# A change to a kernel

A Trainium2 kernel in Tile for eight cores. Each change is traced through the code before it is run; then its result is given, and at the end why.

## The inputs

From the reference program:

~~~python
D_MODEL = 2048
BATCH = 1
SEQ = 512
DEPTH = 1
RET_HEADS = 8
RET_QK_DIM = 128
RET_V_DIM = 128
RET_QK_WIDTH = RET_HEADS * RET_QK_DIM
RET_WIDTH = RET_HEADS * RET_V_DIM
CONV_WIDTH = D_MODEL // 2
CONV_GROUPS = 8
CONV_K = 3
CHUNK = 128
N_BRANCH = 2
ROPE_BASE = 10000.0
EPS = 1e-6
COL_SIZES = (RET_QK_WIDTH, RET_QK_WIDTH, RET_WIDTH, RET_WIDTH,
             CONV_WIDTH, CONV_WIDTH, CONV_WIDTH, CONV_WIDTH,
             N_BRANCH * D_MODEL)
COL_SPLITS = tuple(int(c) for c in np.cumsum(COL_SIZES)[:-1])
IN_COLS = int(sum(COL_SIZES))
BRANCH_WIDTH = RET_WIDTH
kernel_name = "hybrid_retention_shortconv_gated_block"
_drawn_inputs = setup_float32
def setup_float32(seed: int = 0) -> dict:
    key = jax.random.key(0)
    ks = jax.random.split(key, 12)
    f32 = jnp.float32
    x = jax.random.normal(ks[0], (BATCH, SEQ, D_MODEL), f32)
    norm_gain = 1.0 + 0.02 * jax.random.normal(ks[1], (DEPTH, D_MODEL), f32)
    w_in = jax.random.normal(ks[2], (DEPTH, D_MODEL, IN_COLS), f32) * D_MODEL ** -0.5
    base_logit = jnp.log(2.0 ** (5.0 + jnp.arange(RET_HEADS, dtype=f32)) - 1.0)
    decay_logit_fwd = base_logit[None] + 0.1 * jax.random.normal(ks[3], (DEPTH, RET_HEADS), f32)
    decay_logit_bwd = base_logit[None] + 0.1 * jax.random.normal(ks[4], (DEPTH, RET_HEADS), f32)
    ret_gn_gain = 1.0 + 0.02 * jax.random.normal(ks[5], (DEPTH, RET_WIDTH), f32)
    conv_w = jax.random.normal(ks[6], (DEPTH, CONV_K, CONV_WIDTH), f32) * CONV_K ** -0.5
    w_branch = jax.random.normal(ks[7], (DEPTH, N_BRANCH, BRANCH_WIDTH, D_MODEL), f32) * BRANCH_WIDTH ** -0.5
    w_out = jax.random.normal(ks[8], (DEPTH, D_MODEL, D_MODEL), f32) * D_MODEL ** -0.5
    final_gain = 1.0 + 0.02 * jax.random.normal(ks[9], (D_MODEL,), f32)
    return {"x": x, "norm_gain": norm_gain, "w_in": w_in,
            "decay_logit_fwd": decay_logit_fwd, "decay_logit_bwd": decay_logit_bwd,
            "ret_gn_gain": ret_gn_gain, "conv_w": conv_w, "w_branch": w_branch,
            "w_out": w_out, "final_gain": final_gain}
def setup_float32(seed=0):
    import zlib
    import numpy as np
    out = dict(_drawn_inputs(seed))
    spreads = {}
    factors = {'norm_gain': 3.16, 'ret_gn_gain': 8.0, 'final_gain': 2.784}
    for name, (base, spread) in spreads.items():
        noise = np.random.default_rng([zlib.crc32(name.encode()), seed]).standard_normal(out[name].shape)
        drawn = base * np.exp(spread * noise) if base else spread * noise
        out[name] = __import__('jax').numpy.asarray(drawn.astype(out[name].dtype))
    for name, factor in factors.items():
        out[name] = (out[name] * factor).astype(out[name].dtype)
    return out
def setup_inputs():
    return {k: jnp.asarray(v).astype(jnp.bfloat16) for k, v in setup_float32(0).items()}
~~~

## The kernel

This version passes the check below.

~~~python
import numpy as np
from concourse import bass, mybir
from concourse.libnrt import PhysicalAddress
from concourse.masks import make_identity
from concourse.replica_groups import get_dma_mask_from_physical, logical_to_physical_core_id
F32 = mybir.dt.float32
BF16 = mybir.dt.bfloat16
ACT = mybir.ActivationFunctionType
OP = mybir.AluOpType
AX = mybir.AxisListType
ENG = mybir.EngineType
S = 512
D = 2048
NK = 16
EPS = 1e-6
SET_LN_EXP = "natural_log_exp_and_others"
SET_TANH = "exp_and_others"
LOCAL = [0, 1, 8, 9, 2, 10]
SHARED = [3, 4, 5, 6, 7, 11, 12, 13, 14, 15]
KORDER = LOCAL + SHARED
TA = 384
TB = S - TA
def input_shard_spec():
    return {}
def _rope_tables():
    pos = np.arange(S, dtype=np.float32)
    inv = (np.float32(10000.0) ** (-np.arange(0, 128, 2, dtype=np.float32) / 128)).astype(np.float32)
    ang = inv[:, None] * pos[None, :]
    cos, sin = np.cos(ang), np.sin(ang)
    return (
        np.concatenate([cos, cos], 0).astype(np.float32),
        np.concatenate([-sin, sin], 0).astype(np.float32),
    )
def kernel(tc, ins, outs):
    nc = tc.nc
    out = outs[0]
    pid = nc.partition_id()
    groups = [list(range(8))]
    x, w_in = ins["x"], ins["w_in"]
    cos_np, sin_np = _rope_tables()
    cos_d = nc.inline_tensor(cos_np, name="rope_cos")
    sin_d = nc.inline_tensor(sin_np, name="rope_sin")
    mm = nc.tensor.matmul
    act = nc.scalar.activation
    tt = nc.vector.tensor_tensor
    ts = nc.vector.tensor_scalar
    stt = nc.vector.scalar_tensor_tensor
    with (
        tc.sbuf_pool(name="big", bufs=1) as big,
        tc.sbuf_pool(name="wk", bufs=1) as wk,
        tc.psum_pool(name="ps", bufs=1) as ps,
    ):
        xs = [big.tile([128, 4, 256], BF16, name=f"xs{i}") for i in range(3)]
        rows = big.tile([128, 1024], BF16, name="rows")
        hL = {k: big.tile([128, S], BF16, name=f"hL{k}") for k in LOCAL}
        hs_own = big.tile([128, 10, 64], BF16, name="hs_own")
        hs_all = big.tile([128, 8, 10, 64], BF16, name="hs_all")
        rb_own = big.tile([128, 64], F32, name="rb_own")
        rb_all = big.tile([128, 8, 64], F32, name="rb_all")
        wA = [big.tile([128, 6, 128], BF16, name=f"wA{k}") for k in range(NK)]
        wB = [big.tile([128, 4, 2, 128], BF16, name=f"wB{k}") for k in range(4)]
        wm = [big.tile([128, 4, 2, 256], BF16, name=f"wm{k}", tag=f"wm{k}") for k in range(4)]
        wbr = [big.tile([128, 8, 256], BF16, name=f"wbr{i}") for i in range(2)]
        wo = big.tile([128, NK, 256], BF16, name="wo")
        br_all = [big.tile([128, 8, S], BF16, name=f"br_all{i}") for i in range(2)]
        mg_all = [big.tile([128, 8, 2, n], BF16, name=f"mg_all{i}") for i, n in enumerate((TA, TB))]
        fin_all = [big.tile([128, 8, 136], F32, name=f"fin_all{i}") for i in range(4)]
        xc = big.tile([128, 4, 256], BF16, name="xc")
        rb = rb_all[:].rearrange("p r t -> p (r t)")
        def b16(nm, n=S, tag=None):
            return wk.tile([128, n], BF16, name=nm, tag=tag or nm)
        def f32(nm, n=S, tag=None):
            return wk.tile([128, n], F32, name=nm, tag=tag or nm)
        bank_n = [0]
        def bank(i, dt=F32, n=S):
            bank_n[0] += 1
            return ps.tile([128, n], dt, name=f"b{i}_{bank_n[0]}", tag=f"b{i}")
        ident = b16("ident", 128)
        make_identity(nc, ident[:])
        for t in range(4):
            (nc.gpsimd if t == 3 else nc.vector).memset(fin_all[t][:], 0.0)
        shared = [rb_all, hs_all, *br_all, *mg_all, *fin_all]
        with (
            tc.collective(replica_groups=groups, shared_outs=[t[:] for t in shared], sems=10) as cc,
            tc.manual_schedule(engines={ENG.PE, ENG.Activation, ENG.DVE, ENG.Pool, ENG.SP}),
        ):
            def bcast(i, dst, src, pattern):
                inc = cc.remote_dma_broadcast_einops(dst[:], src[:], remote_sem=cc.sems[i], repeat=pattern)
                cc.wait_inc(cc.sems[i], inc, acquire=[dst[:]])
            def send_to_rank0(i, dst, src):
                for arm in tc.SwitchCoreId([ENG.Pool], n=128):
                    rank = arm.logical % 8
                    to = logical_to_physical_core_id(arm.logical - rank, arm.node_id_4)
                    pa = PhysicalAddress.from_phys(to)
                    mask = get_dma_mask_from_physical(arm.pa.phys, to)
                    use = sum(1 << e for e in [e for e in range(16) if mask >> e & 1][:8])
                    cc.remote_dma(
                        dst[:, rank, :],
                        src[:],
                        remote_sem=cc.sems[i],
                        pid=pa.pnc,
                        routing_id=pa.rid,
                        dma_engine_mask=use,
                    )
                    if rank == 0:
                        cc.wait_inc(cc.sems[i], 64, acquire=[dst[:]])
            gsm = wk.tile([16, 128], BF16, name="gsm")
            csm = wk.tile([4, 128], BF16, name="csm")
            def load_strip(i, c0, eng):
                eng.dma_start(out=xs[i][:], in_=x[0, :, c0 : c0 + 256].rearrange("(b p) d -> p b d", p=128))
            def load_wA(k, eng):
                r = w_in[0, k * 128 : (k + 1) * 128, 0:8192].rearrange("p (j c) -> p j c", j=8)
                eng.dma_start(out=wA[k][:], in_=r[:, 0:6, bass.ds(pid * 128, 128)])
            def load_wB(q, eng):
                r = w_in[0, q * 512 : (q + 1) * 512, 0:8192].rearrange("(k p) (j c) -> p k j c", p=128, j=8)
                for g in range(2):
                    eng.dma_start(out=wB[q][:, :, g, :], in_=r[:, :, 6 + g, bass.ds(pid * 128, 128)])
            load_strip(0, 0, nc.sync)
            nc.scalar.dma_start(out=gsm[:], in_=ins["norm_gain"][0, :].rearrange("(k p) -> k p", p=128))
            load_strip(1, 1024, nc.sync)
            load_wA(0, nc.scalar)
            for h in range(2):
                nc.scalar.dma_start(
                    out=rows[h * 64 : (h + 1) * 64, :], in_=x[0, bass.ds(pid * 64, 64), h * 1024 : (h + 1) * 1024]
                )
            load_wA(1, nc.sync)
            load_wA(8, nc.sync)
            for h in range(2):
                nc.sync.dma_start(
                    out=xs[2][:, :, h * 128 : (h + 1) * 128],
                    in_=x[0, :, h * 1024 + 256 : h * 1024 + 384].rearrange("(b p) d -> p b d", p=128),
                )
            for k in (9, 2, 10):
                load_wA(k, nc.sync)
            lgt = wk.tile([128, 2], BF16, name="lgt")
            for i, nm in enumerate(("decay_logit_fwd", "decay_logit_bwd")):
                nc.gpsimd.dma_start(out=lgt[:, i : i + 1], in_=ins[nm][0:1, bass.ds(pid, 1)].broadcast_to([128, 1]))
            nc.gpsimd.dma_start(out=csm[0:3, :], in_=ins["conv_w"][0, :, bass.ds(pid * 128, 128)])
            nc.gpsimd.dma_start(out=csm[3:4, :], in_=ins["ret_gn_gain"][:, bass.ds(pid * 128, 128)])
            onesf = f32("onesf", 128)
            nc.gpsimd.memset(onesf[:], 1.0)
            ones = b16("ones", 128)
            nc.gpsimd.memset(ones[:], 1.0)
            eps = f32("eps", 1)
            nc.gpsimd.memset(eps[:], EPS)
            ub = b16("ub", S + 2)
            nc.gpsimd.memset(ub[:, 0:1], 0.0)
            nc.gpsimd.memset(ub[:, S + 1 : S + 2], 0.0)
            diff = f32("diff", 896)
            nc.gpsimd.iota(diff[:], [[1, 896]], base=-384, channel_multiplier=-1, allow_small_or_imprecise_dtypes=True)
            nc.scalar.preload_act_table_set(SET_LN_EXP)
            i2 = f32("i2", 64)
            tt(i2[:], ident[:, 0:64], ident[:, 64:128], OP.add)
            perm = b16("perm", 128)
            nc.vector.tensor_copy(perm[:, 0:64], ident[:, 64:128])
            nc.vector.tensor_copy(perm[:, 64:128], ident[:, 0:64])
            accA = [bank(2 + i) for i in range(6)]
            gT = f32("gT", 16)
            cT = f32("cT", 4)
            def rhs_of(k, r0=0, r1=8):
                if k in hL:
                    return hL[k][:, r0 * 64 : r1 * 64]
                return hs_all[:, r0:r1, SHARED.index(k), :]
            def as_out(ap, k):
                return ap if k in hL else ap.rearrange("p (r t) -> p r t", t=64)
            def step_a(k):
                for i in range(6):
                    mm(
                        as_out(accA[i][:], k),
                        wA[k][:, i, :],
                        rhs_of(k),
                        start=k == KORDER[0],
                        stop=k == KORDER[-1],
                    )
            tpn = [0]
            def transp(k):
                si, off = {0: (0, 0), 1: (0, 128), 8: (1, 0), 9: (1, 128), 2: (2, 0), 10: (2, 128)}[k]
                tp = bank(tpn[0] % 2, BF16)
                tpn[0] += 1
                for b in range(4):
                    nc.tensor.transpose(tp[:, b * 128 : (b + 1) * 128], xs[si][:, b, off : off + 128], ident[:])
                ts(hL[k][:], tp[:], gT[:, k : k + 1], None, OP.mult)
            pt = bank(0, BF16, 16)
            nc.tensor.transpose(pt[:], gsm[:], ident[0:16, 0:16])
            tpn[0] += 1
            nc.vector.tensor_copy(gT[:], pt[:])
            transp(0)
            transp(1)
            step_a(0)
            sp = bank(tpn[0] % 2, BF16, 640)
            tpn[0] += 1
            for i in range(5):
                nc.tensor.transpose(sp[:, i * 128 : (i + 1) * 128], rows[:, (3 + i) * 128 : (4 + i) * 128], ident[:])
            spv = sp[:].rearrange("p (i h t) -> p i h t", i=5, h=2)
            for h in range(2):
                tt(
                    hs_own[:, h * 5 : (h + 1) * 5, :],
                    spv[:, :, h, :],
                    gT[:, h * 8 + 3 : h * 8 + 8].unsqueeze(2).broadcast_to([128, 5, 64]),
                    OP.mult,
                )
            bcast(0, hs_all, hs_own, "R p k t -> S p R k t")
            nc.gpsimd.memset(wA[3][0:1, 0, 0:2], 0.0)
            sqj = b16("sqj", 1024)
            ssq = f32("ssq", 1)
            act(sqj[:], rows[:], ACT.Square, accum_out=ssq[:])
            ssd = f32("ssd", 64)
            ts(ssd[:], i2[:], ssq[:], None, OP.mult)
            step_a(1)
            sb = bank(tpn[0] % 2, F32, 64)
            tpn[0] += 1
            mm(sb[:], onesf[:], ssd[:], start=True, stop=True)
            rbl = f32("rbl", 64)
            act(rbl[:], sb[:], ACT.Ln, scale=1.0 / D, bias=eps[:])
            act(rb_own[:], rbl[:], ACT.Exp, scale=-0.5)
            bcast(1, rb_all, rb_own, "R p t -> S p R t")
            transp(8)
            transp(9)
            step_a(8)
            transp(2)
            step_a(9)
            transp(10)
            step_a(2)
            step_a(10)
            pt2 = bank(tpn[0] % 2, BF16, 4)
            nc.tensor.transpose(pt2[:], csm[:], ident[0:4, 0:4])
            ts(cT[:], pt2[:], 0.5, None, OP.mult)
            cos, sin = f32("cos"), f32("sin")
            fgain = b16("fgain", 256)
            for k in SHARED[:6]:
                load_wA(k, nc.sync)
            nc.sync.dma_start(out=cos[:], in_=cos_d[:, :])
            nc.sync.dma_start(out=sin[:], in_=sin_d[:, :])
            for k in SHARED[6:]:
                load_wA(k, nc.sync)
            for q in range(4):
                load_wB(q, nc.sync)
            for q in range(4):
                r = w_in[0, q * 512 : (q + 1) * 512, 8192:12288].rearrange("(k p) (b d) -> p k b d", p=128, b=2)
                for b in range(2):
                    nc.sync.dma_start(out=wm[q][:, :, b, :], in_=r[:, :, b, bass.ds(pid * 256, 256)])
            for b in (1, 0):
                nc.sync.dma_start(
                    out=wbr[b][:],
                    in_=ins["w_branch"][0, b].rearrange("(k p) d -> p k d", p=128)[:, :, bass.ds(pid * 256, 256)],
                )
            nc.sync.dma_start(
                out=wo[:], in_=ins["w_out"][0].rearrange("(k p) d -> p k d", p=128)[:, :, bass.ds(pid * 256, 256)]
            )
            nc.sync.dma_start(
                out=xc[:], in_=x[0].rearrange("(b p) d -> p b d", p=128)[:, :, bass.ds(pid * 256, 256)]
            )
            nc.sync.dma_start(
                out=fgain[:], in_=ins["final_gain"][bass.ds(pid * 256, 256)].unsqueeze(0).broadcast_to([128, 256])
            )
            lgf = f32("lgf", 2)
            t_a = f32("t_a", 2)
            act(t_a[:], lgt[:], ACT.Abs)
            act(t_a[:], t_a[:], ACT.Exp, scale=-1.0)
            act(t_a[:], t_a[:], ACT.Ln, bias=1.0)
            ts(lgf[:], lgt[:], 0.0, None, OP.min)
            tt(lgf[:], lgf[:], t_a[:], OP.subtract)
            nlgb = f32("nlgb", 1)
            ts(nlgb[:], lgf[:, 1:2], -1.0, None, OP.mult)
            dec = f32("dec", 896)
            ts(dec[:], diff[:], 0.0, lgf[:, 0:1], OP.max, OP.mult)
            ts(diff[:], diff[:], 0.0, nlgb[:], OP.min, OP.mult)
            tt(dec[:], dec[:], diff[:], OP.add)
            act(dec[:], dec[:], ACT.Exp)
            ts(dec[:], dec[:], 128.0 ** -0.5, None, OP.mult)
            nc.scalar.preload_act_table_set(SET_TANH)
            rb2 = f32("rb2")
            tt(rb2[:], rb, rb, OP.mult)
            tt(cos[:], cos[:], rb, OP.mult)
            tt(sin[:], sin[:], rb, OP.mult)
            for k in SHARED:
                step_a(k)
            aq, ak, av, agr, acb, acc_c = accA
            qa, ka, tq, tk, vT = b16("qa"), b16("ka"), b16("tq"), b16("tk"), b16("vT")
            ccn, cbn, gcn, grn = b16("ccn"), b16("cbn"), b16("gcn"), b16("grn")
            act(ka[:], ak[:], ACT.Copy)
            tt(tk[:], ak[:], cos[:], OP.mult)
            act(qa[:], aq[:], ACT.Copy)
            tt(tq[:], aq[:], cos[:], OP.mult)
            tt(vT[:], av[:], rb, OP.mult)
            tt(grn[:], agr[:], rb, OP.mult)
            tgr = f32("tgr", tag="diff")
            act(tgr[:], grn[:], ACT.Tanh, scale=0.5)
            def step_b(acc, g, k0, k1):
                for n in range(k0, k1):
                    k = KORDER[n]
                    mm(as_out(acc[:], k), wB[k // 4][:, k % 4, g, :], rhs_of(k), start=n == 0, stop=n == NK - 1)
            acx = bank(0)
            step_b(acx, 0, 0, 9)
            rk = bank(1)
            mm(rk[:], perm[:], ka[:], start=True, stop=True)
            rq = bank(3)
            mm(rq[:], perm[:], qa[:], start=True, stop=True)
            kr, qr = b16("kr"), b16("qr")
            tt(kr[:], rk[:], sin[:], OP.mult)
            tt(kr[:], kr[:], tk[:], OP.add)
            tt(qr[:], rq[:], sin[:], OP.mult)
            tt(qr[:], qr[:], tq[:], OP.add)
            tt(ccn[:], acc_c[:], rb2[:], OP.mult)
            step_b(acx, 0, 9, NK)
            vp = bank(2, BF16)
            for b in range(4):
                nc.tensor.transpose(vp[:, b * 128 : (b + 1) * 128], vT[:, b * 128 : (b + 1) * 128], ident[:])
            vt = b16("vt")
            act(vt[:], vp[:], ACT.Copy)
            ats = []
            for jb in range(4):
                sc = bank([4, 1, 3, 2][jb])
                mm(sc[:], kr[:, jb * 128 : (jb + 1) * 128], qr[:], start=True, stop=True)
                at = b16(f"at{jb}", tag=["qa", "ka", "tq", "tk"][jb])
                tt(at[:], sc[:], dec[:, 384 - 128 * jb : 896 - 128 * jb], OP.mult)
                ats.append(at)
            gconv = bank(5)
            step_b(gconv, 1, 0, 9)
            ob = bank(4)
            for jb in range(4):
                mm(ob[:], vt[:, jb * 128 : (jb + 1) * 128], ats[jb][:], start=jb == 0, stop=jb == 3)
            step_b(gconv, 1, 9, NK)
            ms = bank(0)
            tt(ub[:, 1 : S + 1], acx[:], ccn[:], OP.mult)
            cv = f32("cv")
            act(cv[:], ub[:, 0:S], ACT.Copy, scale=cT[:, 0:1])
            stt(grn[:], tgr[:], 1.0, grn[:], OP.add, OP.mult)
            ts(grn[:], grn[:], cT[:, 3:4], None, OP.mult)
            osq = b16("osq")
            act(osq[:], ob[:], ACT.Square)
            og, bret = b16("og"), b16("bret")
            tt(og[:], ob[:], grn[:], OP.mult)
            stt(cv[:], ub[:, 1 : S + 1], cT[:, 1:2], cv[:], OP.mult, OP.add)
            stt(cv[:], ub[:, 2 : S + 2], cT[:, 2:3], cv[:], OP.mult, OP.add)
            tt(cbn[:], acb[:], rb, OP.mult)
            tt(cbn[:], cbn[:], cv[:], OP.mult)
            tgc = f32("tgc", tag="cv")
            tt(gcn[:], gconv[:], rb, OP.mult)
            act(tgc[:], gcn[:], ACT.Tanh, scale=0.5)
            nc.scalar.preload_act_table_set(SET_LN_EXP)
            mm(ms[:], ones[:], osq[:], start=True, stop=True)
            orr = f32("orr", tag="diff")
            act(orr[:], ms[:], ACT.Ln, scale=1.0 / 128, bias=eps[:])
            act(orr[:], orr[:], ACT.Exp, scale=-0.5)
            nc.scalar.preload_act_table_set(SET_TANH)
            stt(gcn[:], tgc[:], 1.0, gcn[:], OP.add, OP.mult)
            bconv = b16("bconv")
            tt(bconv[:], cbn[:], gcn[:], OP.mult)
            bcast(2, br_all[1], bconv, "R p f -> S p R f")
            tt(bret[:], og[:], orr[:], OP.mult)
            bcast(3, br_all[0], bret, "R p f -> S p R f")
            RNG = [(0, 6), (6, 8)]
            gates = {}
            def gate(h, dt, br, bk):
                r0, r1 = RNG[h]
                n = (r1 - r0) * 64
                acc = bank(bk, F32, n)
                for i, k in enumerate(KORDER):
                    mm(
                        as_out(acc[:], k),
                        wm[k // 4][:, k % 4, br, dt * 128 : (dt + 1) * 128],
                        rhs_of(k, r0, r1),
                        start=i == 0,
                        stop=i == NK - 1,
                    )
                gn = wk.tile([128, n], BF16, name=f"gn{h}{dt}{br}", tag=f"gn{h}")
                tt(gn[:], acc[:], rb[:, r0 * 64 : r1 * 64], OP.mult)
                gs = wk.tile([128, n], F32, name=f"gs{h}{dt}{br}")
                act(gs[:], gn[:], ACT.Tanh, scale=0.5)
                gates[h, dt, br] = gs
            def up(h, bks):
                r0, r1 = RNG[h]
                n = (r1 - r0) * 64
                mg = wk.tile([128, 2, n], BF16, name=f"mg{h}")
                us = {}
                for i, (br, dt) in enumerate([(1, 0), (1, 1), (0, 0), (0, 1)]):
                    acc = bank(bks[i], F32, n)
                    for k in range(8):
                        mm(
                            acc[:],
                            wbr[br][:, k, dt * 128 : (dt + 1) * 128],
                            br_all[br][:, k, r0 * 64 : r1 * 64],
                            start=k == 0,
                            stop=k == 7,
                        )
                    u = wk.tile([128, n], BF16, name=f"u{h}{br}{dt}")
                    stt(u[:], gates[h, dt, br][:], 1.0, acc[:], OP.add, OP.mult)
                    us[br, dt] = u
                    if br == 0:
                        tt(mg[:, dt, :], us[0, dt][:], us[1, dt][:], OP.add)
                bcast(4 + h, mg_all[h], mg, "R p t f -> S p R t f")
            def fin(t, bk):
                h, tl = (0, t) if t < 3 else (1, 0)
                acc = bank(bk, F32, 256)
                for k in range(NK):
                    mm(
                        acc[:],
                        mg_all[h][:, k // 2, k % 2, tl * 128 : (tl + 1) * 128],
                        wo[:, k, :],
                        start=k == 0,
                        stop=k == NK - 1,
                    )
                y = f32(f"y{t}", 256, tag=f"y{t % 2}")
                stt(y[:], acc[:], 0.5, xc[:, t, :], OP.mult, OP.add)
                pay = f32(f"pay{t}", 136)
                nc.gpsimd.memset(pay[:, 128:136], 0.0)
                sqy = b16(f"sqy{t}", 256)
                act(sqy[:], y[:], ACT.Square, accum_out=pay[:, 128:129])
                tt(pay[:, 0:128].bitcast(BF16), y[:], fgain[:], OP.mult)
                send_to_rank0(6 + t, fin_all[t], pay)
            def store(t):
                ot = big.tile([128, 8, 256], BF16, name=f"ot{t}", tag=f"wm{t}")
                st = f32(f"st{t}", 1)
                nc.vector.tensor_reduce(
                    st[:], fin_all[t][:, :, 128:129].rearrange("p r o -> p (r o)"), axis=AX.X, op=OP.add
                )
                act(st[:], st[:], ACT.Ln, scale=1.0 / D, bias=eps[:])
                act(st[:], st[:], ACT.Exp, scale=-0.5)
                ts(ot[:], fin_all[t][:].bitcast(BF16)[:, :, 0:256], st[:], None, OP.mult)
                nc.sync.dma_start(
                    out=out[0, t * 128 : (t + 1) * 128, :].rearrange("p (r f) -> p r f", r=8), in_=ot[:]
                )
            gate(0, 0, 1, 1)
            gate(0, 1, 1, 2)
            gate(0, 0, 0, 3)
            gate(0, 1, 0, 5)
            up(0, [6, 7, 4, 0])
            gate(1, 0, 1, 0)
            gate(1, 1, 1, 1)
            gate(1, 0, 0, 2)
            gate(1, 1, 0, 3)
            nc.scalar.preload_act_table_set(SET_LN_EXP)
            up(1, [4, 5, 6, 7])
            fin(0, 0)
            fin(1, 1)
            fin(2, 2)
            store(0)
            fin(3, 3)
            store(1)
            store(2)
            store(3)
~~~

## The check

Each version is built for the chip and then run in the instruction-level simulator with its race detector on. The run must end, and the outputs must be finite and agree with the reference within bounds. A version can fail by a data race, a semaphore race, a deadlock, NaN or inf, wrong values, a read of memory that it has not written, or a refusal by the build. The simulator fills memory that was never written with NaN and refuses most reads of bytes that still belong to an earlier tile. Tile gives a tile its slot at its first write; tiles of one tag take their slots in the order in which the code first writes them, while other ready work may be reordered; a deadlock over slots is found when the kernel is built. The race detector takes semaphore waits and drains, with what follows from them, as order. Queue order serves between TensorE's matmuls and transposes, except in the row-tile case below; on another engine it does not order a compute instruction's write after an earlier compute instruction's read, whatever the distance. It also counts as data races, when nothing orders them, two engines on one PSUM bank and 32-partition quadrant, reads included; two matmuls from different row tiles of one tiling mode into one bank and quadrant; and two Pool instructions in which different Q7 cores both read or both write the same 16 partitions, the cores being counted from each operand's start partition. A wait on an engine's compute instruction covers its earlier compute instructions. Most reads of SBUF or PSUM bytes last written under another tensor's name are refused, padding included.

## Change 1, to the kernel above

~~~diff
--- before.py
+++ after.py
@@ -15,8 +15,9 @@
 EPS = 1e-6
 SET_LN_EXP = "natural_log_exp_and_others"
 SET_TANH = "exp_and_others"
-LOCAL = [0, 1, 8, 9, 2, 10]
-SHARED = [3, 4, 5, 6, 7, 11, 12, 13, 14, 15]
+LOCAL = [0, 1, 2, 3, 4, 5]
+SHARED = [6, 7, 8, 11, 12, 13, 9, 10, 14, 15]
+NS1 = 6
 KORDER = LOCAL + SHARED
 TA = 384
 TB = S - TA
@@ -53,8 +54,8 @@
         xs = [big.tile([128, 4, 256], BF16, name=f"xs{i}") for i in range(3)]
         rows = big.tile([128, 1024], BF16, name="rows")
         hL = {k: big.tile([128, S], BF16, name=f"hL{k}") for k in LOCAL}
-        hs_own = big.tile([128, 10, 64], BF16, name="hs_own")
-        hs_all = big.tile([128, 8, 10, 64], BF16, name="hs_all")
+        hs_own = [big.tile([128, n, 64], BF16, name=f"hs_own{n}") for n in (NS1, 10 - NS1)]
+        hs_all = [big.tile([128, 8, n, 64], BF16, name=f"hs_all{n}") for n in (NS1, 10 - NS1)]
         rb_own = big.tile([128, 64], F32, name="rb_own")
         rb_all = big.tile([128, 8, 64], F32, name="rb_all")
         wA = [big.tile([128, 6, 128], BF16, name=f"wA{k}") for k in range(NK)]
@@ -77,19 +78,23 @@
             return ps.tile([128, n], dt, name=f"b{i}_{bank_n[0]}", tag=f"b{i}")
         ident = b16("ident", 128)
         make_identity(nc, ident[:])
-        for t in range(4):
-            (nc.gpsimd if t == 3 else nc.vector).memset(fin_all[t][:], 0.0)
-        shared = [rb_all, hs_all, *br_all, *mg_all, *fin_all]
+        warm = b16("warm")
+        nc.vector.memset(warm[:], 0.0)
+        shared = [rb_all, *hs_all, *br_all, *mg_all, *fin_all]
         with (
-            tc.collective(replica_groups=groups, shared_outs=[t[:] for t in shared], sems=10) as cc,
+            tc.collective(replica_groups=groups, shared_outs=[t[:] for t in shared], sems=11) as cc,
             tc.manual_schedule(engines={ENG.PE, ENG.Activation, ENG.DVE, ENG.Pool, ENG.SP}),
         ):
             def bcast(i, dst, src, pattern):
                 inc = cc.remote_dma_broadcast_einops(dst[:], src[:], remote_sem=cc.sems[i], repeat=pattern)
                 cc.wait_inc(cc.sems[i], inc, acquire=[dst[:]])
             def send_to_rank0(i, dst, src):
+                nc.vector.tensor_copy(dst[:, 0, :], src[:])
                 for arm in tc.SwitchCoreId([ENG.Pool], n=128):
                     rank = arm.logical % 8
+                    if rank == 0:
+                        cc.wait_inc(cc.sems[i], 56, acquire=[dst[:, 1:8, :]])
+                        continue
                     to = logical_to_physical_core_id(arm.logical - rank, arm.node_id_4)
                     pa = PhysicalAddress.from_phys(to)
                     mask = get_dma_mask_from_physical(arm.pa.phys, to)
@@ -102,8 +107,6 @@
                         routing_id=pa.rid,
                         dma_engine_mask=use,
                     )
-                    if rank == 0:
-                        cc.wait_inc(cc.sems[i], 64, acquire=[dst[:]])
             gsm = wk.tile([16, 128], BF16, name="gsm")
             csm = wk.tile([4, 128], BF16, name="csm")
             def load_strip(i, c0, eng):
@@ -116,22 +119,24 @@
                 for g in range(2):
                     eng.dma_start(out=wB[q][:, :, g, :], in_=r[:, :, 6 + g, bass.ds(pid * 128, 128)])
             load_strip(0, 0, nc.sync)
-            nc.scalar.dma_start(out=gsm[:], in_=ins["norm_gain"][0, :].rearrange("(k p) -> k p", p=128))
-            load_strip(1, 1024, nc.sync)
+            nc.sync.dma_start(out=gsm[:], in_=ins["norm_gain"][0, :].rearrange("(k p) -> k p", p=128))
             load_wA(0, nc.scalar)
+            own = x[0, bass.ds(pid * 64, 64), :]
             for h in range(2):
                 nc.scalar.dma_start(
-                    out=rows[h * 64 : (h + 1) * 64, :], in_=x[0, bass.ds(pid * 64, 64), h * 1024 : (h + 1) * 1024]
+                    out=rows[h * 64 : (h + 1) * 64, 384:1024], in_=own[:, 768 + h * 640 : 768 + (h + 1) * 640]
                 )
             load_wA(1, nc.sync)
-            load_wA(8, nc.sync)
+            load_strip(1, 256, nc.sync)
+            load_wA(2, nc.sync)
+            load_wA(3, nc.sync)
+            load_strip(2, 512, nc.sync)
             for h in range(2):
-                nc.sync.dma_start(
-                    out=xs[2][:, :, h * 128 : (h + 1) * 128],
-                    in_=x[0, :, h * 1024 + 256 : h * 1024 + 384].rearrange("(b p) d -> p b d", p=128),
+                nc.scalar.dma_start(
+                    out=rows[h * 64 : (h + 1) * 64, 0:384], in_=own[:, h * 384 : (h + 1) * 384]
                 )
-            for k in (9, 2, 10):
-                load_wA(k, nc.sync)
+            load_wA(4, nc.sync)
+            load_wA(5, nc.sync)
             lgt = wk.tile([128, 2], BF16, name="lgt")
             for i, nm in enumerate(("decay_logit_fwd", "decay_logit_bwd")):
                 nc.gpsimd.dma_start(out=lgt[:, i : i + 1], in_=ins[nm][0:1, bass.ds(pid, 1)].broadcast_to([128, 1]))
@@ -151,6 +156,8 @@
             nc.scalar.preload_act_table_set(SET_LN_EXP)
             i2 = f32("i2", 64)
             tt(i2[:], ident[:, 0:64], ident[:, 64:128], OP.add)
+            ident2 = b16("ident2", 128)
+            ts(ident2[:], ident[:], 2.0, None, OP.mult)
             perm = b16("perm", 128)
             nc.vector.tensor_copy(perm[:, 0:64], ident[:, 64:128])
             nc.vector.tensor_copy(perm[:, 64:128], ident[:, 0:64])
@@ -160,7 +167,8 @@
             def rhs_of(k, r0=0, r1=8):
                 if k in hL:
                     return hL[k][:, r0 * 64 : r1 * 64]
-                return hs_all[:, r0:r1, SHARED.index(k), :]
+                n = SHARED.index(k)
+                return hs_all[0][:, r0:r1, n, :] if n < NS1 else hs_all[1][:, r0:r1, n - NS1, :]
             def as_out(ap, k):
                 return ap if k in hL else ap.rearrange("p (r t) -> p r t", t=64)
             def step_a(k):
@@ -174,39 +182,48 @@
                     )
             tpn = [0]
             def transp(k):
-                si, off = {0: (0, 0), 1: (0, 128), 8: (1, 0), 9: (1, 128), 2: (2, 0), 10: (2, 128)}[k]
+                si, off = k // 2, (k % 2) * 128
                 tp = bank(tpn[0] % 2, BF16)
                 tpn[0] += 1
                 for b in range(4):
                     nc.tensor.transpose(tp[:, b * 128 : (b + 1) * 128], xs[si][:, b, off : off + 128], ident[:])
                 ts(hL[k][:], tp[:], gT[:, k : k + 1], None, OP.mult)
+            def warm_up(n):
+                for _ in range(n):
+                    mm(accA[5][:], warm[:, 0:128], warm[:], start=True, stop=True)
+            warm_up(6)
             pt = bank(0, BF16, 16)
             nc.tensor.transpose(pt[:], gsm[:], ident[0:16, 0:16])
             tpn[0] += 1
             nc.vector.tensor_copy(gT[:], pt[:])
             transp(0)
             transp(1)
+            warm_up(2)
             step_a(0)
             sp = bank(tpn[0] % 2, BF16, 640)
             tpn[0] += 1
             for i in range(5):
                 nc.tensor.transpose(sp[:, i * 128 : (i + 1) * 128], rows[:, (3 + i) * 128 : (4 + i) * 128], ident[:])
             spv = sp[:].rearrange("p (i h t) -> p i h t", i=5, h=2)
-            for h in range(2):
-                tt(
-                    hs_own[:, h * 5 : (h + 1) * 5, :],
-                    spv[:, :, h, :],
-                    gT[:, h * 8 + 3 : h * 8 + 8].unsqueeze(2).broadcast_to([128, 5, 64]),
-                    OP.mult,
-                )
-            bcast(0, hs_all, hs_own, "R p k t -> S p R k t")
-            nc.gpsimd.memset(wA[3][0:1, 0, 0:2], 0.0)
+            for p0, pn, part in ((0, 3, 0), (3, 2, 1)):
+                for h in range(2):
+                    tt(
+                        hs_own[part][:, h * pn : (h + 1) * pn, :],
+                        spv[:, p0 : p0 + pn, h, :],
+                        gT[:, 6 + h * 5 + p0 : 6 + h * 5 + p0 + pn].unsqueeze(2).broadcast_to([128, pn, 64]),
+                        OP.mult,
+                    )
+                bcast((0, 10)[part], hs_all[part], hs_own[part], "R p k t -> S p R k t")
+            nc.gpsimd.memset(wA[6][0:1, 0, 0:2], 0.0)
             sqj = b16("sqj", 1024)
             ssq = f32("ssq", 1)
             act(sqj[:], rows[:], ACT.Square, accum_out=ssq[:])
+            transp(2)
+            transp(3)
+            step_a(1)
             ssd = f32("ssd", 64)
             ts(ssd[:], i2[:], ssq[:], None, OP.mult)
-            step_a(1)
+            step_a(2)
             sb = bank(tpn[0] % 2, F32, 64)
             tpn[0] += 1
             mm(sb[:], onesf[:], ssd[:], start=True, stop=True)
@@ -214,14 +231,10 @@
             act(rbl[:], sb[:], ACT.Ln, scale=1.0 / D, bias=eps[:])
             act(rb_own[:], rbl[:], ACT.Exp, scale=-0.5)
             bcast(1, rb_all, rb_own, "R p t -> S p R t")
-            transp(8)
-            transp(9)
-            step_a(8)
-            transp(2)
-            step_a(9)
-            transp(10)
-            step_a(2)
-            step_a(10)
+            transp(4)
+            transp(5)
+            for k in (3, 4, 5):
+                step_a(k)
             pt2 = bank(tpn[0] % 2, BF16, 4)
             nc.tensor.transpose(pt2[:], csm[:], ident[0:4, 0:4])
             ts(cT[:], pt2[:], 0.5, None, OP.mult)
@@ -273,6 +286,8 @@
             tt(rb2[:], rb, rb, OP.mult)
             tt(cos[:], cos[:], rb, OP.mult)
             tt(sin[:], sin[:], rb, OP.mult)
+            for t in range(4):
+                nc.vector.memset(fin_all[t][:], 0.0)
             for k in SHARED:
                 step_a(k)
             aq, ak, av, agr, acb, acc_c = accA
@@ -393,21 +408,20 @@
             def fin(t, bk):
                 h, tl = (0, t) if t < 3 else (1, 0)
                 acc = bank(bk, F32, 256)
+                mm(acc[:], ident2[:], xc[:, t, :], start=True, stop=False)
                 for k in range(NK):
                     mm(
                         acc[:],
                         mg_all[h][:, k // 2, k % 2, tl * 128 : (tl + 1) * 128],
                         wo[:, k, :],
-                        start=k == 0,
+                        start=False,
                         stop=k == NK - 1,
                     )
-                y = f32(f"y{t}", 256, tag=f"y{t % 2}")
-                stt(y[:], acc[:], 0.5, xc[:, t, :], OP.mult, OP.add)
                 pay = f32(f"pay{t}", 136)
                 nc.gpsimd.memset(pay[:, 128:136], 0.0)
                 sqy = b16(f"sqy{t}", 256)
-                act(sqy[:], y[:], ACT.Square, accum_out=pay[:, 128:129])
-                tt(pay[:, 0:128].bitcast(BF16), y[:], fgain[:], OP.mult)
+                act(sqy[:], acc[:], ACT.Square, scale=0.5, accum_out=pay[:, 128:129])
+                stt(pay[:, 0:128].bitcast(BF16), acc[:], 0.5, fgain[:], OP.mult, OP.mult)
                 send_to_rank0(6 + t, fin_all[t], pay)
             def store(t):
                 ot = big.tile([128, 8, 256], BF16, name=f"ot{t}", tag=f"wm{t}")
@@ -417,26 +431,30 @@
                 )
                 act(st[:], st[:], ACT.Ln, scale=1.0 / D, bias=eps[:])
                 act(st[:], st[:], ACT.Exp, scale=-0.5)
-                ts(ot[:], fin_all[t][:].bitcast(BF16)[:, :, 0:256], st[:], None, OP.mult)
-                nc.sync.dma_start(
-                    out=out[0, t * 128 : (t + 1) * 128, :].rearrange("p (r f) -> p r f", r=8), in_=ot[:]
-                )
+                v = fin_all[t][:].bitcast(BF16)[:, :, 0:256]
+                o = out[0, t * 128 : (t + 1) * 128, :].rearrange("p (r f) -> p r f", r=8)
+                ts(ot[:, 0:5, :], v[:, 0:5, :], st[:], None, OP.mult)
+                act(ot[:, 5:8, :], v[:, 5:8, :], ACT.Copy, scale=st[:])
+                for arm in tc.SwitchCoreId([ENG.SP], n=128):
+                    if arm.logical % 8 == 0:
+                        nc.sync.dma_start(out=o[:, 5:8, :], in_=ot[:, 5:8, :])
+                        nc.sync.dma_start(out=o[:, 0:5, :], in_=ot[:, 0:5, :])
             gate(0, 0, 1, 1)
             gate(0, 1, 1, 2)
             gate(0, 0, 0, 3)
             gate(0, 1, 0, 5)
             up(0, [6, 7, 4, 0])
-            gate(1, 0, 1, 0)
-            gate(1, 1, 1, 1)
-            gate(1, 0, 0, 2)
-            gate(1, 1, 0, 3)
+            gate(1, 0, 1, 1)
+            gate(1, 1, 1, 2)
+            gate(1, 0, 0, 3)
+            gate(1, 1, 0, 5)
             nc.scalar.preload_act_table_set(SET_LN_EXP)
-            up(1, [4, 5, 6, 7])
-            fin(0, 0)
-            fin(1, 1)
-            fin(2, 2)
+            up(1, [6, 7, 4, 0])
+            fin(0, 1)
+            fin(1, 2)
             store(0)
-            fin(3, 3)
+            fin(2, 3)
             store(1)
+            fin(3, 5)
             store(2)
             store(3)
~~~

### Trace

1. The hunks in order.
 - Constants: `LOCAL` becomes 0..5, `SHARED` becomes 6, 7, 8, 11, 12, 13, 9, 10, 14, 15, and `NS1 = 6` is added.
 - `hs_own` and `hs_all` split into two tiles each (6 and 4 k-slots).
 - The `fin_all` memsets leave the preamble, `warm` is added, and `sems=11`.
 - `send_to_rank0`: rank 0 copies locally, sends nothing and waits for 56 on slots 1..7.
 - Loads: `gsm` moves to SP, strips sit at columns 0, 256 and 512, and `rows` gets a new layout.
 - `ident2`, `rhs_of`, `transp` indices and `warm_up` into `accA[5]` (bank 7).
 - Two broadcasts on sems 0 and 10; the Pool memset moves to `wA[6]`.
 - `step_a` and `transp` order; `fin_all` memsets on DVE mid-kernel.
 - `fin`: residual through PE, `y` dropped.
 - `store`: scaling split between DVE and ACT, output DMA only in rank-0 arms.
 - Banks of the second gates, second ups and fins.

2. Does `rows` still hold a whole row, and do the transposes get the right columns? `384:1024` takes `own` 768..1408 (h=0) and 1408..2048 (h=1). `0:384` takes 0..384 and 384..768. All 2048 columns appear once, so `ssq` with `i2` still gives the full sum. Transpose i reads `rows` from (3+i)*128, which is k=6+i for h=0 and k=11+i for h=1. The `Square` over all of `rows` comes after both loads in the code, so Tile orders it behind both.

3. Slot order. Part 0 has p0=0, pn=3: h=0 writes slots 0..2 with gT 6:9 (k 6,7,8); h=1 writes slots 3..5 with gT 11:14 (k 11,12,13). Part 1 has p0=3, pn=2: gT 9:11 gives k 9,10 and gT 14:16 gives k 14,15. `SHARED` is 6,7,8,11,12,13 then 9,10,14,15. `rhs_of(13)` gives n=5 in tile 0; `rhs_of(9)` gives n=6, slot 0 of tile 1; `rhs_of(15)` gives slot 3. All agree.

4. `transp`: si=k//2 and off=(k%2)*128. k=0 reads columns 0..128 of x, k=3 reads 384..512, k=5 reads 640..768. `wA` 0..5 are loaded early and the other ten in the `SHARED` loops. Nothing is left unwritten.

5. Banks 0 and 1 by `tpn`: pt 0, transp(0) 1, transp(1) 0, sp 1, transp(2) 0, transp(3) 1, sb 0, transp(4) 1, transp(5) 0, pt2 1, then `acx` 0 and `rk` 1. Can a slot wait close a cycle? sp waits for the `ts` of hL[0]; transp(3) waits for the four `tt` on sp; transp(5) waits for ACT's `Ln` on sb. Each reader depends only on earlier work. `ssd` sits on DVE behind the `ts` of hL[2] and hL[3], which need only PE work placed before `sb`. No cycle.

6. `warm_up` writes all of bank 7 with `start=True`. Does it spoil `acc_c`? `step_a(0)` has `start=k == KORDER[0]`, true at k=0, so each bank's first real matmul clears the bits and overwrites. Warm-ups and `step_a` are all TensorE full-array matmuls in order. `warm` is memset first.

7. Broadcasts and sends to rank 0: sems 0..5, 6..9 and 10 are eleven distinct numbers, each used once. Every core sends part 0 before it can wait for part 0, then the same for part 1, so even a blocking Pool wait has no cycle. The memset on `wA[6]` precedes `load_wA(6)`, the first of `SHARED`, which overwrites those two elements before `step_a(6)`.

8. Moved memsets: can a remote write reach rank 0's `fin_all[t]` before rank 0's own memset? A peer sends after its `fin(t)`, whose matmuls read all of `mg_all[h]`, hence rank 0's part. Rank 0's `bcast(4 + h, ...)` waits for DVE's `tt(mg...)`, issued after the memsets on DVE. A wait on an engine's compute instruction covers its earlier compute instructions. The chain is memset, mg, broadcast, the peer's `wait_inc`, PE, pay, remote write, and semaphores carry it throughout. Closed.

9. Count of 56. The old wait of 64 took eight senders, and `[:8]` caps each at 8, so each gave exactly 8; seven give 56. Slot 0 comes from `nc.vector.tensor_copy(dst[:, 0, :], src[:])`, whose source is complete: bf16 in 0:128, the accumulator at 128, and the Pool memset over 128:136. The copy reads bf16 pairs as fp32; finite bf16 cannot make an fp32 NaN. Remote writes touch slots 1..7 only, disjoint from slot 0. On other ranks slots 1..7 keep the zeros, so `store` reads written, finite bytes.

10. Waits at the tail. On rank 0 Pool waits inside `fin(0)` before `memset(pay[:, 128:136])` of `fin(1)`, so its ACT and DVE follow the peers. The peers take no wait on rank 0 after `mg_all[1]`, and rank 0 broadcast that before `fin(0)`. No cycle.

11. `fin` arithmetic: `ident2.T @ xc` gives 2x, exact in bf16, with `start=True` over the 256 columns; sixteen matmuls add M. Then 0.5*acc = x + 0.5M, the former `y`. Square with scale 0.5 and the product with `fgain` follow. The `stt` has one PSUM input and one SBUF input, which the Trainium skill's PSUM page allows. ACT and DVE both read `acc`'s bank: is that a collision? Tile serializes two engines on one bank within one tensor, so the reads are ordered.

12. Later banks: gates 1,2,3,5, ups 6,7,4,0, fins 1,2,3,5. Each previous tenant is read by a `tt` or `stt` earlier in the code, so slots free in order.

13. `store`: `ot` shape [128,8,256] equals the `wm` slot, free after the last gate. DVE writes 0:5 and ACT writes 5:8, disjoint and together complete. `st` is a [128,1] fp32 scale, legal for ACTIVATE, and Copy is filler in every set by the skill's ScalarE page. ACT reading `st` just written by ACT is a dependency that Tile guards.

14. Output only on rank 0: is `out` unwritten elsewhere a failure? Before the change the other ranks held zeros in `fin_all` and stored zeros, which would not match the reference, so the comparison must rest on rank 0. Rank 0 writes 0:5 and 5:8 of all four row blocks. How the build handles unequal arms of the SP switch is not printed; the Pool switch already had a wait in one kind of arm only.

15. Space: `warm` (1 KiB) and `ident2` (256 B) come in, the two `y` slots (2 KiB) go out; the split tiles sum to the same. Net use falls.

16. Weighing: no fault was found. The riskiest new access is the remote write into `fin_all` against the mid-kernel memset, closed by rank 0's own `bcast(4 + h, mg_all[h], mg, ...)` standing behind DVE. What remains open is the unwritten `out` on the other ranks and the switch on SP. The forecast is a pass.

Verdict before the run: it passes the check (chance of passing: 83 in 100).

### Result

The version passed the check.

## Why change 1 passed

A near version failed with a data race:

~~~text
concourse.bass_interp.WorkerRaceCondition: Worker process crashed during simulation: 1 (exit code 1)
Worker 1 raised bass_rust.RaceCondition: Multi-core race on fin_all0_157: prior op issued by core 0, current op issued by core 1 (detected on core 0)
WRITE(fin_all0_157) without proper synchronization with prior op WRITE(fin_all0_157) which is core 0 Pool instruction #19, but this WRITE is only synchronized with core 0 Pool instructions through #18.
Prior Instruction I-335 :  PL Memset out=[dt.float32@fin_all0_157_set:[[1088, 128], [1, 1088]]] mode=Const constant=0  layer=timed_kernel
[cut]
~~~

From that version to this one:

~~~diff
--- before.py
+++ after.py
@@ -239,6 +239,4 @@
             nc.tensor.transpose(pt2[:], csm[:], ident[0:4, 0:4])
             ts(cT[:], pt2[:], 0.5, None, OP.mult)
-            for t in range(4):
-                nc.gpsimd.memset(fin_all[t][:], 0.0)
             cos, sin = f32("cos"), f32("sin")
             fgain = b16("fgain", 256)
@@ -289,4 +287,6 @@
             tt(cos[:], cos[:], rb, OP.mult)
             tt(sin[:], sin[:], rb, OP.mult)
+            for t in range(4):
+                nc.vector.memset(fin_all[t][:], 0.0)
             for k in SHARED:
                 step_a(k)
~~~

The riskiest place is the zeroing of `fin_all`, now done mid-kernel on every core, and seven peers later write rank 0's copy. `nc.vector.memset(fin_all[t][:], 0.0)` keeps it ordered. Rank 0's broadcast of `mg` waits for `tt(mg[:, dt, :], us[0, dt][:], us[1, dt][:], OP.add)`, a later DVE compute instruction, and a wait on an engine's compute instruction covers its earlier compute instructions, a rule the check states. A peer's `fin(t)` reads `mg_all`, acquired on the broadcast's semaphore, before it computes `pay` and sends. So every remote write follows rank 0's memset.

The near version zeroed the same tiles with `nc.gpsimd.memset` after `ts(cT[:], pt2[:], 0.5, None, OP.mult)`. Its message names that Pool memset on core 0, #19, against core 1's write to `fin_all0`, synchronized with core 0's Pool only through #18. The chain through `mg` carries DVE's progress but had not taken in that Pool instruction. Moving the memset to DVE puts it on the engine whose work the chain waits for.

The new wait of 56 also holds: seven senders at 8 each, slot 0 filled by `nc.vector.tensor_copy(dst[:, 0, :], src[:])`.

On a chip. No chip run of this version is shown, and a pass in the simulator leaves that open.

The trace in hindsight. The forecast was right, and step 8 decided it with the chain through DVE and `mg`. Its "read all of `mg_all[h]`" is too wide for the first three: each `fin(t)` reads 128 columns of every rank's part, which still takes in rank 0's. Step 10 is false: "On rank 0 Pool waits inside `fin(0)` before `memset(pay[:, 128:136])` of `fin(1)`". `cc.wait_inc` executes nothing by default and holds no engine; later accesses to `dst[:, 1:8, :]` on rank 0 wait for 56. Its finding of no cycle stands. Step 12 holds for the banks that changed, but before the first `up` bank 0 holds `ms`, which ACT's `Ln` reads and no `tt` or `stt`; that read is also earlier in the code.

Step 14 rested on unprinted checking of the other ranks' `out` and left open the unequal arms of the SP switch; the pass settles both for this check. Step 7's numbers recount correctly: sems 0 to 10 are eleven.

To carry over. When zeroing of a buffer that peers write remotely is moved, check that the peers' sends follow, through semaphores, the zeroing itself or a later compute instruction of its engine; another engine's progress covers it only if that engine waited for it.
